# A change to a kernel

A Trainium2 kernel in raw Bass. Each change is traced through the code before it is run; then its result is given, and at the end why.

## The inputs

From the reference program:

~~~python
D_MODEL = 1024
BATCH = 1
SEQ = 256
DEPTH = 2
N_HEADS = 8
N_KV_HEADS = 2
HEAD_DIM = 64
ATTN_WIDTH = N_HEADS * HEAD_DIM
KV_WIDTH = N_KV_HEADS * HEAD_DIM
WINDOW = 128
BLOCK = 128
ROPE_DIM = HEAD_DIM // 4
ROPE_THETA = 500000.0
CONV_WIDTH = D_MODEL - ATTN_WIDTH
CONV_K = 3
MIX_WIDTH = ATTN_WIDTH + CONV_WIDTH
IN_WIDTH = ATTN_WIDTH + 2 * KV_WIDTH + 3 * CONV_WIDTH
SPLITS = (ATTN_WIDTH, ATTN_WIDTH + KV_WIDTH, ATTN_WIDTH + 2 * KV_WIDTH,
          ATTN_WIDTH + 2 * KV_WIDTH + CONV_WIDTH, ATTN_WIDTH + 2 * KV_WIDTH + 2 * CONV_WIDTH)
N_EXPERT_GROUPS = 4
EXPERTS_PER_GROUP = 8
N_EXPERTS = N_EXPERT_GROUPS * EXPERTS_PER_GROUP
TOP_K = 2
D_EXPERT = 512
MOE_BLOCK = 256
EPS = 1e-6
NEG_INF = -1e30
HEAD_DIM_2 = 128
ATTN_WIDTH_2 = N_HEADS * HEAD_DIM_2
IDX_HEADS = 16
IDX_DIM = 64
TOPK_MAX = 256
Q_BLOCK = 128
D_RNN = 1408
RNN_BLOCKS = 16
RNN_BLOCK_DIM = D_RNN // RNN_BLOCKS
CONV_WIDTH_2 = 4
LRU_C = 8.0
ROPE_THETA_2 = 10000.0
NORM_EPS = 1e-6
def setup_inputs(seed=0):
    out = dict(first_inputs(seed))
    for name, value in second_inputs(seed + 1).items():
        if name != "x":
            out[name + "_2"] = value
    return out
def setup_inputs(seed=0):
    import zlib
    import numpy as np
    out = dict(_drawn_inputs(seed))
    spreads = {}
    factors = {'attn_sink': 8.0,
     'norm_conv_out': 3.192,
     'b_router_group': 6.436,
     'b_router_expert': 4.127,
     'norm_g_2': 2.76,
     'conv_b_2': 3.291,
     'b_rg_2': 8.0,
     'b_ig_2': 8.0,
     'final_g_2': 2.78}
    for name, (base, spread) in spreads.items():
        noise = np.random.default_rng([zlib.crc32(name.encode()), seed]).standard_normal(out[name].shape)
        drawn = base * np.exp(spread * noise) if base else spread * noise
        out[name] = __import__('jax').numpy.asarray(drawn.astype(out[name].dtype))
    for name, factor in factors.items():
        out[name] = (out[name] * factor).astype(out[name].dtype)
    return out
~~~

## The kernel

This version passes the check below. Parts that the changes do not touch are left out, as marked.

~~~python
from contextlib import ExitStack
import numpy as np
import concourse.bass as bass
from concourse import mybir
F32 = mybir.dt.float32
F32R = mybir.dt.float32r
I32 = mybir.dt.int32
BF16 = mybir.dt.bfloat16
ALU = mybir.AluOpType
ACT = mybir.ActivationFunctionType
AX = mybir.AxisListType
P = 128
SEQ = 256
NT = SEQ // P
D = 1024
KD = D // P
DEPTH = 2
EPS = 1e-6
# ... lines 19 to 37 left out
ID = 64
TOPK = min(256, SEQ // 4)
RNN = 1408
RT = RNN // P
# ... lines 42 to 51 left out
BETWEEN = 2 * DEPTH
SECOND = BETWEEN + 1
FINAL = SECOND + DEPTH
FFN_STAGES = [2 * _layer + 1 for _layer in range(DEPTH)]
RING = 6
BESIDE = 1
RING2 = 4
CHUNKS = 4
EXTRA = 2
SLOT_F = 4096
# ... lines 62 to 67 stand in the diff
NBP = len(BLOCK_PAIRS)
COLS = {}
_at = 0
# ... lines 71 to 82 left out
def psum_tiles():
    names = []
    for layer in range(DEPTH):
# ... lines 86 to 101 left out
    for layer in range(DEPTH):
        names += [("hT", SECOND + layer, 0), ("hT", SECOND + layer, 1)]
        names += [("rope", layer, 0), ("hT", SECOND + layer, 2), ("hT", SECOND + layer, 3), ("rope", layer, 1)]
        for c in range(2, 14, 2):
            names += [("rope", layer, c), ("rope", layer, c + 1), ("ropeT", layer, c - 2), ("ropeT", layer, c - 1)]
# ... lines 107 to 114 stand in the diff
        for h in range(HEADS):
            names += [("S2", layer, h + 1)] if h + 1 < HEADS else []
            names += [("PT2", layer, h)]
            names += [("ga", layer, h + 1)] if h + 1 < HEADS else []
            names += [("Y2", layer, h)]
        names += [("mb", layer, j) for j in range(8)]
# ... lines 121 to 126 stand in the diff
    def __init__(self, eng, own, base=None):
        self.eng, self.own, self.base, self.n, self.last = eng, own, base or {}, {}, None
    def value(self, sem):
# ... lines 130 to 139 left out
    def settle(self):
        if self.last is not None:
            self.eng.wait_ge(*self.last)
def program(nc, x_in, cols_in, rows_in, rope1_in, gains_in, router_in, w_in, w_out, w_gate, w_up, w_down,
            positions, w_in2, w_lru, w_oa, w_or, w_o, out):
    with ExitStack() as ctx:
        def sem(name):
            return ctx.enter_context(nc.semaphore(name))
        ring = ctx.enter_context(nc.sbuf_tensor("ring", [P, RING2, SLOT_F], F32))
        x = ctx.enter_context(nc.sbuf_tensor("x", [P, NT, D], F32))
        with nc.sbuf_tensor("h", [P, NT, D], F32) as h:
            pass
        h_others = ctx.enter_context(nc.sbuf_tensor("h_others", [P, 2, NT, D], BF16))
        with nc.sbuf_tensor("hT", [P, KD, SEQ], F32) as hT:
            pass
        act_hi = ctx.enter_context(nc.sbuf_tensor("act_hi", [P, KD, SEQ], F32R))
# ... lines 156 to 158 left out
        before = ctx.enter_context(nc.sbuf_tensor("before", [P, P], F32))
# ... lines 160 to 172 left out
        stat = ctx.enter_context(nc.sbuf_tensor("stat", [P, 64], F32))
# ... lines 174 to 178 left out
        with nc.sbuf_tensor("work", [P, WORK], F32) as work:
# ... lines 180 to 245 left out
        ui = carve("b2", RT, SEQ)
# ... lines 247 to 268 left out
        def over_work(*parts, kind=F32R):
            got, over = [], 0
            with ExitStack() as once:
                for name, at, *shape in parts:
                    if at > over:
                        once.enter_context(nc.sbuf_tensor(f"below_{name}", [P, at - over], F32))
# ... lines 275 to 277 left out
        ui_hi_rest, merged_lo_t, ui_lo, gated = over_work(("ui_hi_rest", 6 * SEQ, RT - KD, SEQ),
# ... lines 279 to 285 left out
        ctx.enter_context(nc.sbuf_tensor("under_work", [P, WORK], F32))
        with nc.sbuf_tensor("ring_tail", [P, RING - RING2, SLOT_F], F32) as ring_tail:
            pass
        w_hi = ctx.enter_context(nc.sbuf_tensor("w_hi", [P, CHUNKS, 512], F32R))
        w_lo = ctx.enter_context(nc.sbuf_tensor("w_lo", [P, CHUNKS, 512], F32R))
        stream = ctx.enter_context(nc.sbuf_tensor("stream", [P, KD, 2, SEQ], F32R))
        hT_hi, hT_lo = stream[:, :, 0], stream[:, :, 1]
# ... lines 293 to 306 left out
        sumsq_ready = sem("sumsq_ready")
        mean_ready = sem("mean_ready")
# ... lines 309 to 342 left out
        chunk_hi = sem("chunk_hi")
# ... lines 344 to 347 left out
        rnn_gated = sem("rnn_gated")
        root_ready = sem("root_ready")
        hidden_ready = sem("hidden_ready")
        relu_ready = sem("relu_ready")
# ... lines 352 to 360 left out
        merged_lo = sem("merged_lo")
        ui_hi_ready = sem("ui_hi_ready")
        ui_lo_ready = sem("ui_lo_ready")
        gated_hi = sem("gated_hi")
        gated_lo = sem("gated_lo")
        def bank(name):
            return banks[TILE[name] % BANKS]
# ... lines 368 to 371 left out
        def full(eng, name):
            eng.wait_ge(psum_full[TILE[name] % BANKS], uses(name))
        def emptied(eng, name):
            eng.wait_ge(psum_read[TILE[name] % BANKS], uses(name))
        def col(layer, name, k, rows_=slice(0, P)):
# ... lines 377 to 387 left out
        GATE_TILES = [("gc", 0), ("gc", 1), ("u", 0), ("u", 1)] + [z for beside in BESIDE_HEAD[:6] for z in beside]
        PIECE_OF = {"gc": 2, "u": 3, "gb": 4}
        MIX_CHUNKS = ([(0, k, 1, 0, 512, ("q", 1) if k == KD - 1 else None) for k in range(KD)]
# ... lines 391 to 435 left out
        PROPE, PXR, PV, PLRU, PGR, PGA, PMB, PMA, PO = 0, 7, 10, 12, 14, 17, 19, 27, 35
# ... lines 437 to 444 left out
        def arrive2(eng, layer, j):
            at = layer * NB2 + j
            kind, _, n = B2_PIECES[j]
            eng.wait_ge(w_loaded["b2"][at % RING2], 16 * (at // RING2 + 1))
            if kind == "lru":
                return ring[:, at % RING2, 0:n].rearrange("p (b n) -> p b n", n=P)
            return piece(at % RING2, RT if kind == "or" else KD, n)
        def arrived_words(eng, layer, j):
            arrive2(eng, layer, j)
            return ring[:, (layer * NB2 + j) % RING2]
        SPLIT = ([(PROPE + c // 2, ("rope", c + 1), KD * 512) for c in range(2, 12, 2)]
                 + [(PXR, ("xr", 3), KD * 512), (PXR + 1, ("xr", 7), KD * 512), (PXR + 2, ("xr", 10), KD * 384)]
                 + [(PV, ("v", 1), KD * 512), (PV + 1, ("v", 3), KD * 512)]
                 + [(PGR, ("gr", 3), KD * 512), (PGR + 1, ("gr", 7), KD * 512), (PGR + 2, ("gr", 10), KD * 384)]
                 + [z for pc in range(4) for z in ((PMB + 2 * pc, None, KD * 256),
                                                   (PMB + 2 * pc + 1, ("mb", 2 * pc + 1), RT * 256))]
# ... lines 461 to 463 left out
        QXR, QV, QGR, QPAIR = 5, 8, 10, 13
        PAIRS = 8
        QO = QPAIR + 2 * PAIRS
        def chunks_of(q):
            return KD if SPLIT[q][2] == KD * 384 else -(-SPLIT[q][2] // 512)
        CHUNK0 = [sum(chunks_of(z) for z in range(q)) for q in range(len(SPLIT) + 1)]
        MARKED0 = [sum(chunks_of(z) - (SPLIT[z][1] is not None) for z in range(q)) for q in range(len(SPLIT) + 1)]
        def chunk(layer, q, c):
            return layer * CHUNK0[-1] + CHUNK0[q] + c
        def chunk_left(eng, g):
            layer, r = divmod(g, CHUNK0[-1])
            q = next(z for z in range(len(SPLIT)) if r < CHUNK0[z + 1])
            c, tile = r - CHUNK0[q], SPLIT[q][1]
            if tile is not None and c == chunks_of(q) - 1:
                full(eng, (tile[0], layer, tile[1]))
            else:
                eng.wait_ge(chunk_used, layer * MARKED0[-1] + MARKED0[q] + c + 1)
        def chunk_words(words, q, c):
            n = SPLIT[q][2]
            return words[:, c * 512:min(c * 512 + 512, n)]
# ... lines 484 to 486 left out
        PER_PAIR = 6
# ... lines 488 to 655 left out
        def _(act):
# ... lines 657 to 661 left out
            def square(stage, t):
                S(act.activation(h[:, t], x[:, t], ACT.Square, accum_out=stat[:, t:t + 1]), sumsq_ready)
            def copy_hT(stage, *tiles):
                for j in tiles:
                    full(act, ("hT", stage, j))
                    act.copy(hT_part(j), bank(("hT", stage, j))[:].rearrange("p (a b) -> p a b", b=P)
                             ).then_inc(psum_read[TILE[("hT", stage, j)] % BANKS], 1)
            def empty(name, dst, src, func=ACT.Copy, **kw):
                full(act, name)
                act.activation(dst, src, func, **kw).then_inc(psum_read[TILE[name] % BANKS], 1)
# ... lines 672 to 681 left out
            for layer in range(DEPTH):
                def round_chunks(cs):
                    for c in cs:
                        src = mix_weights(act, layer, c)
                        if layer * NMC + c >= CHUNKS:
                            mix_left(act, layer, c)
                        act.copy(mix_part(w_hi, layer, c), src).then_inc(mix_hi, 1)
                def round_hT(j):
                    full(act, ("hT", 2 * layer, j))
                    act.copy(hT_hi[:, 4 * (j % 2):4 * (j % 2) + 4, j // 2 * P:(j // 2 + 1) * P],
                             bank(("hT", 2 * layer, j))[:].rearrange("p (a b) -> p a b", b=P)).then_inc(x_hi1, 1)
# ... lines 693 to 722 left out
                def exponentials(hh):
                    act.wait_ge(negmax, layer * HEADS + hh + 1)
                    st = stat[:, 16 + 8 * (hh % 2):24 + 8 * (hh % 2)]
                    for qb in range(NT):
                        S(act.activation(s1[:, hh % 2, qb], s1[:, hh % 2, qb], ACT.Exp, bias=st[:, 2 + qb:3 + qb],
                                         accum_out=st[:, 4 + qb:5 + qb]))
# ... lines 729 to 738 left out
                for hh in range(HEADS):
# ... lines 740 to 743 left out
                    for nm, j in BESIDE_HEAD[hh]:
# ... lines 745 to 752 left out
                        else:
                            half = done_tiles - len(GATE_TILES)
# ... lines 755 to 775 left out
                act.activation(stat[:, 40:42], stat[:, 38:40], ACT.Exp).then_inc(route_exp_out, 1)
                load_gain(2 * layer + 2)
                if layer == DEPTH - 1:
                    full(act, ("rank", layer, 0))
                    act.dma_start(gain_second, gains_in[SECOND]).then_inc(gain_second_loaded, 16)
                M = moe[layer]
                def turn(i, first):
                    def m_full(m):
                        act.wait_ge(M[f"full{4 + m % 4}"], i * PER_BANK + (m // 4 + 1))
# ... lines 785 to 788 left out
                    for p in range(4):
# ... lines 790 to 792 left out
                        act.copy(gathered(0), m_bank(m)[:]).then_inc(M[f"read{4 + m % 4}"], 1)
                        if first and layer == 0 and p == 1:
                            second_block_tables()
                        if first and p == 0:
                            for t in range(NT):
                                act.copy(h_thirds[0][:, t], h[:, t]).then_inc(M["part1"], 1)
                            for t in range(NT):
                                act.wait_ge(M["rest1"], NT)
                                act.copy(h_thirds[1][:, t], h_rest[:, t]).then_inc(M["part2"], 1)
# ... lines 802 to 810 left out
                        act.copy(hidT, m_bank(m)[:]).then_inc(M[f"read{4 + m % 4}"], 1)
# ... lines 812 to 817 left out
                turn(0, True)
                act.wait_ge(trips_ready, layer + 1)
# ... lines 820 to 825 stand in the diff
            for layer in range(DEPTH):
                stage = SECOND + layer
# ... lines 828 to 836 stand in the diff
                    emptied(act, ("hT", stage, j))
                act.copy(hT_hi, hT[:]).then_inc(hT_hi_ready, 1)
                def round_weights(q, k0, k1):
                    w = arrive2(act, layer, SPLIT[q][0])
                    for k in range(k0, k1):
                        g = chunk(layer, q, k)
                        if g >= CHUNKS:
                            chunk_left(act, g - CHUNKS)
                        act.copy(w_hi[:, g % CHUNKS, 0:w.shape[2]], w[:, k]).then_inc(chunk_hi, 1)
                def empty_ropeT(c):
                    name = ("ropeT", layer, c)
                    if c < 12:
                        dst = (qT, kT, iqT)[c // 4]
                        pc, t = (c % 4) // 2, c % 2
# ... lines 851 to 855 left out
                def empty_v(j):
                    pc, t = j // 2, j % 2
# ... lines 858 to 867 left out
                round_weights(QXR, CHUNKS, KD)
                for q in (QXR, QXR + 1, QXR + 2):
                    round_weights(q + 1, 0, CHUNKS)
                    for j in range(4 * (q - QXR), min(4 * (q - QXR) + 4, RT)):
# ... lines 872 to 887 stand in the diff
                for j in range(RT):
                    emptied(act, ("xr", layer, j))
                for part, js in enumerate((range(0, 5), range(5, 8), range(8, RT))):
                    for j in js:
# ... lines 892 to 908 left out
                def silu_gates(j):
                    if j >= 8:
                        act.wait_ge(rnn_gated, RT * layer + j - 7)
# ... lines 912 to 929 stand in the diff
                for j in range(8, RT):
                    silu_gates(j)
                exponentials2(0)
                gate(0)
                for hh in range(HEADS):
                    empty(("PT2", layer, hh), pT2[:, hh % 2], bank(("PT2", layer, hh))[:, 0:3 * P])
# ... lines 936 to 963 stand in the diff
                            emptied(act, (nm, layer, j - 2) if j >= 2 else ("mb", layer, 6 + j))
                        S(act.activation(s2.rearrange("p a b -> p (a b)")[:, (j % 2) * SEQ:(j % 2 + 1) * SEQ],
                                         bank((nm, layer, j))[:, 0:SEQ], ACT.Sigmoid), sig_ready)
                    if pair == 0:
                        for half in range(2):
                            act.wait_ge(attn_gated, 2 * layer + half + 1)
                            act.copy(gated[:, 0, 4 * half:4 * half + 4], qT[:, 4 * half:4 * half + 4]).then_inc(gated_hi, 1)
                    if nm == "ma":
                        round_merged(j0)
                        round_merged(j0 + 1)
                    if pair + 1 < PAIRS:
# ... lines 975 to 984 stand in the diff
            def mean_square(stage, t):
                dve.wait_ge(sumsq_ready, NT * stage + t + 1)
                dve.tensor_scalar(stat[:, 2 + t:3 + t], stat[:, t:t + 1], 1.0 / D, EPS, ALU.mult, ALU.add
                                  ).then_inc(mean_ready, 1)
            def root_known(stage, t):
                dve.wait_ge(rstd_ready, NT * stage + t + 1 + min((stage + 1) // 2, DEPTH))
            def scale_rows(stage, t, dst=h, k0=0, k1=KD):
                if stage == SECOND:
                    dve.wait_ge(gain_second_loaded, 16)
                else:
                    dve.wait_ge(gain_loaded, 16 * (stage + (stage < SECOND)))
                by_row = "p (q k) -> p q k"
                into, of, by = dst[:, t], x[:, t], gain_second if stage == SECOND else gain[:]
                if stage in FFN_STAGES:
                    into = into.rearrange("p (k q) -> p q k", k=KD)[:, :, k0:k1]
                    of, by = of.rearrange(by_row, k=KD)[:, :, k0:k1], by.rearrange(by_row, k=KD)[:, :, k0:k1]
                S(dve.scalar_tensor_tensor(out=into, in0=of, scalar=stat[:, 4 + t:5 + t], in1=by,
                                           op0=ALU.mult, op1=ALU.mult), h_ready if k1 == KD else None)
            def normalise(stage, t, dst=h):
                mean_square(stage, t)
                root_known(stage, t)
                scale_rows(stage, t, dst)
            def last_hT(stage):
                name = ("hT", stage, 3)
                full(dve, name)
                dve.tensor_copy(hT_part(3), bank(name)[:].rearrange("p (a b) -> p a b", b=P)
                                ).then_inc(psum_read[TILE[name] % BANKS], 1)
# ... lines 1012 to 1062 left out
            def rest_of_chunks(layer, cs):
                for c in cs:
                    src = mix_weights(dve, layer, c)
# ... lines 1066 to 1068 left out
            def first_mixer(layer):
                stage = 2 * layer
                for j in range(4):
                    name, part = ("hT", stage, j), (slice(4 * (j % 2), 4 * (j % 2) + 4), slice(j // 2 * P, (j // 2 + 1) * P))
                    dve.wait_ge(x_hi1, 4 * layer + j + 1)
                    dve.tensor_tensor(hT_lo[:, part[0], part[1]], bank(name)[:].rearrange("p (a b) -> p a b", b=P),
                                      hT_hi[:, part[0], part[1]], ALU.subtract).then_inc(psum_read[TILE[name] % BANKS], 1)
# ... lines 1076 to 1301 left out
            def experts(layer):
# ... lines 1303 to 1325 left out
                def turn(i, cur, nxt, first):
# ... lines 1327 to 1332 left out
                    for p in range(4):
# ... lines 1334 to 1364 left out
                        for hf in range(2):
# ... lines 1366 to 1369 left out
                            dve.scalar_tensor_tensor(out=y_lo[:, cs], in0=m_bank(m)[:], scalar=slot_gate, in1=y_hi[:, cs],
                                                     op0=ALU.mult, op1=ALU.subtract).then_inc(M[f"read{4 + m % 4}"], 1)
# ... lines 1372 to 1385 left out
            def second(layer):
# ... lines 1387 to 1393 left out
                dve.tensor_tensor(hT_lo, hT[:], hT_hi, ALU.subtract).then_inc(hT_lo_ready, 1)
                for c in range(14):
# ... lines 1396 to 1400 left out
                    half = HD2 // 2 if c < 8 else ID // 2
                    t0 = 0 if c < 8 else HD2 // 2
                    nh = 512 // (2 * half) if c < 12 else 1
                    src = bank(name)[:, 0:nh * 2 * half].rearrange("p (h s d) -> p h s d", h=nh, s=2)
# ... lines 1405 to 1443 left out
                def rest_of_weights(q, k0, k1):
                    w = arrive2(dve, layer, SPLIT[q][0])
                    n = w.shape[2]
                    for k in range(k0, k1):
                        g = chunk(layer, q, k)
                        dve.wait_ge(chunk_hi, g + 1)
                        dve.tensor_tensor(w_lo[:, g % CHUNKS, 0:n], w[:, k], w_hi[:, g % CHUNKS, 0:n], ALU.subtract
                                          ).then_inc(chunk_lo, 1)
                for j in range(12):
                    name = ("dots", layer, j)
                    dve.wait_ge(relu_ready, 12 * layer + j + 1)
                    for piece_ in range(4 if j < 4 else 2):
                        if j < 4:
                            hd = 8 * (j // 2) + 2 * piece_ + j % 2
                            acc, src, qb = wk[:, 0, 0:P], bank(name)[:, piece_ * P:(piece_ + 1) * P], 0
                        else:
                            jj = j - 4
                            hd = 4 * (jj // 2) + 2 * piece_ + jj % 2
                            acc, src, qb = wk[:, 0, P:], bank(name)[:, piece_ * SEQ:(piece_ + 1) * SEQ], 1
# ... lines 1463 to 1490 left out
                for part, js in enumerate((slice(0, 5), slice(5, 8), slice(8, RT))):
                    emptied(dve, ("gates", layer, js.stop - 1))
                    if part == 2:
                        rest_of_weights(QGR, CHUNKS, KD)
                    S(dve.tensor_tensor(ui[:, js], ui[:, js], xc[:, js], ALU.mult))
                    S.settle()
# ... lines 1497 to 1521 stand in the diff
                    b = hh % 2
                    full(dve, name)
                    if hh >= 2:
                        full(dve, ("PT2", layer, hh - 2))
# ... lines 1526 to 1545 left out
                def rest_of_words(q, c0=0, c1=None):
                    words = arrived_words(dve, layer, SPLIT[q][0])
                    for c in range(c0, chunks_of(q) if c1 is None else c1):
                        g = chunk(layer, q, c)
                        dve.wait_ge(chunk_hi, g + 1)
                        src = chunk_words(words, q, c)
                        n = src.shape[1]
                        dve.tensor_tensor(w_lo[:, g % CHUNKS, 0:n], src, w_hi[:, g % CHUNKS, 0:n], ALU.subtract
                                          ).then_inc(chunk_lo, 1)
# ... lines 1555 to 1560 stand in the diff
                    gated_hidden(j)
                for hh in range(HEADS):
# ... lines 1563 to 1584 stand in the diff
                        if nm == "mb":
                            S.marks(dve.tensor_tensor(merged[:, j], sig[j % 2], bank(name)[:, SEQ:], ALU.mult),
                                    psum_read[TILE[name] % BANKS], uses(name))
# ... lines 1588 to 1593 left out
                    if pair == 0:
                        for half in range(2):
                            hs = slice(4 * half, 4 * half + 4)
                            dve.wait_ge(gated_hi, 2 * layer + half + 1)
                            dve.tensor_tensor(gated[:, 1, hs], qT[:, hs], gated[:, 0, hs], ALU.subtract).then_inc(gated_lo, 1)
                    if nm == "ma":
                        rest_of_merged(j0)
                        rest_of_merged(j0 + 1)
                    if pair + 1 < PAIRS:
# ... lines 1603 to 1618 stand in the diff
            S(dve.tensor_scalar(causal[:, 2 * P:], before[:], NEG, None, ALU.mult))
            S.settle()
            for layer in range(DEPTH):
# ... lines 1622 to 1630 left out
        def _(pe):
            def claim(name):
                if TILE[name] >= BANKS:
                    pe.wait_ge(psum_read[TILE[name] % BANKS], uses(name) - 1)
            def done(mm, name):
                mm.then_inc(psum_full[TILE[name] % BANKS], 1)
            def keep_clock(name, n):
                claim(name)
                for _ in range(n):
                    pe.matmul(bank(name)[:, 0:P], zeros[:], ones[:], start=True, stop=True)
            def turn_h(stage, t, idle=0):
                if idle > 0:
                    after_experts = stage == SECOND or (stage > 0 and stage % 2 == 0)
                    keep_clock(next(("hT", stage, j) for j in range(2 * t, 4)
                                    if not after_experts or TILE[("hT", stage, j)] % BANKS >= MOE_BANKS), idle)
                pe.wait_ge(h_ready, NT * stage + t + 1)
                for j in (2 * t, 2 * t + 1):
                    name = ("hT", stage, j)
                    claim(name)
                    for k in range(4):
# ... lines 1651 to 1658 stand in the diff
                    mm = pe.matmul(bank(name)[:, 0:n], hT[:, k, t * P:(t + 1) * P], w[:, k, 0:n],
                                   start=(k == 0), stop=(k == KD - 1))
                done(mm, name)
# ... lines 1662 to 1675 left out
            for layer in range(DEPTH):
                def split_chunk(dst, x_hi, x_lo, c, kk, first, last):
                    hi, lo = mix_part(w_hi, layer, c)[:, kk], mix_part(w_lo, layer, c)[:, kk]
# ... lines 1679 to 1683 left out
                def query_half(half, t):
                    for k in range(half * KD // 2, (half + 1) * KD // 2):
                        chunk_made(k)
                        ts = slice(t * P, (t + 1) * P)
# ... lines 1688 to 1703 left out
                for c in range(4):
                    chunk_made(MC_KV + c)
                    for t in range(NT):
                        ts = slice(t * P, (t + 1) * P)
# ... lines 1708 to 1715 left out
                def gate_tile(nm, j):
# ... lines 1717 to 1719 left out
                    for half, c in enumerate(gate_chunks(GATE_TILES.index((nm, j)))):
                        chunk_made(c)
                        for kk in range(KD // 2):
                            k = half * KD // 2 + kk
                            hi, lo = mix_part(w_hi, layer, c)[:, kk], mix_part(w_lo, layer, c)[:, kk]
# ... lines 1725 to 1733 left out
                for j in range(3):
                    name = ("qkT", layer, j)
                    claim(name)
                    for k in range(2):
                        for t in range(NT):
                            src = (qkv[:, t, (2 * j + k) * P:(2 * j + k + 1) * P] if j < 2 else
# ... lines 1740 to 1754 left out
                def mixer_out(i):
                    hf, t, part = OUT1[i]
                    name = ("out1", layer, i)
                    claim(name)
                    ts = slice(t * P, (t + 1) * P)
# ... lines 1760 to 1960 left out
            for layer in range(DEPTH):
# ... lines 1962 to 2003 left out
                def split_pair(pair, hi, lo, val_ready):
                    nm, j0 = ("mb", 2 * pair) if pair < 4 else ("ma", 2 * pair - 8)
                    names = [(nm, layer, j0), (nm, layer, j0 + 1)]
                    for name in names:
                        claim(name)
                    for part in range(2):
                        q = QPAIR + 2 * pair + part
                        x_hi, x_lo = (hT_hi, hT_lo) if part == 0 else (hi, lo)
                        if part == 1:
                            pe.wait_ge(*val_ready)
                        nk = SPLIT[q][2] // 256
                        for c in range(chunks_of(q)):
                            g = chunk(layer, q, c)
                            pe.wait_ge(chunk_lo, g + 1)
                            for k in range(2 * c, min(2 * c + 2, nk)):
                                for f in range(2):
                                    dst = bank(names[f])[:, part * SEQ:(part + 1) * SEQ]
                                    fs = slice((k % 2) * 256 + f * P, (k % 2) * 256 + (f + 1) * P)
                                    kw = dict(stop=(k == nk - 1), skip_group_check=True)
                                    hi_k, lo_k = x_hi(k) if callable(x_hi) else x_hi[:, k], x_lo[:, k]
                                    pe.matmul(dst, w_hi[:, g % CHUNKS, fs], hi_k, start=(k == 0), **kw)
                                    pe.matmul(dst, w_hi[:, g % CHUNKS, fs], lo_k, start=False, **kw)
                                    mm = pe.matmul(dst, w_lo[:, g % CHUNKS, fs], hi_k, start=False, **kw)
                                    if part == 1 and k == nk - 1:
# ... lines 2028 to 2056 stand in the diff
                        split_product(c // 2 - 1)
                    else:
                        w = arrive2(pe, layer, PROPE + 6)
                        for t in range(NT):
                            by_token(("rope", layer, c + t), w, P, t)
                    turn_rope(c - 2)
                    turn_rope(c - 1)
                turn_rope(12)
# ... lines 2065 to 2074 stand in the diff
                    cnt, w_ = (4, P) if j < 4 else (2, SEQ)
                    for k in range(cnt):
                        for odd in range(2):
# ... lines 2078 to 2080 left out
                                hd, qb = 4 * ((j - 4) // 2) + 2 * k + odd, 1
                            r = slice(64 * odd, 64 * odd + 64)
                            mm = pe.matmul(bank(names[odd])[:, k * w_:(k + 1) * w_], iqT[r, hd // 2, qb * P:(qb + 1) * P],
# ... lines 2084 to 2090 stand in the diff
                for j in range(RT):
                    name = ("gates", layer, j)
                    claim(name)
# ... lines 2094 to 2117 left out
                for hh in range(HEADS):
# ... lines 2119 to 2133 left out
                    pe.matmul(bank(yn)[:, 0:SEQ], vv[:, 0, hs], pT2[:, b, 0:SEQ], start=True, stop=False)
                    done(pe.matmul(bank(yn)[:, P:SEQ], vv[:, 1, hs], pT2[:, b, 2 * P:], start=False, stop=True), yn)
                pe.wait_ge(rnn_gated, RT * (layer + 1))
# ... lines 2137 to 2147 stand in the diff
    whole = np.zeros((RNN, RNN), w.dtype)
    for b in range(RB):
        whole[b * RBD:(b + 1) * RBD, b * RBD:(b + 1) * RBD] = w[b]
# ... lines 2151 to 2189 left out
~~~

## The check

Each version is built for the chip and then run in the instruction-level simulator with its race detector on. The run must end, and the outputs must be finite and agree with the reference within bounds. A version can fail by a data race, a semaphore race, a deadlock, NaN or inf, wrong values, a read of memory that it has not written, or a refusal by the build. The simulator fills memory that was never written with NaN and refuses most reads of bytes that still belong to an earlier tile.

## Change 1, to the kernel above

~~~diff
--- before.py
+++ after.py
@@ -62,6 +62,7 @@
 BANKS = 8
 IDLE_START, IDLE_EXPERTS, IDLE_BETWEEN, IDLE_ROUTER, IDLE_PICKS = 11, 16, 36, 22, 4
 IDLE_ROWS, IDLE_FIRST = 4, 8
+IDLE_LAYER = 6
 MOE_BANKS = 4
 BLOCK_PAIRS = [(j, i) for j in range(RT) for i in range(RT)
                if i * P < -(-(j + 1) * P // RBD) * RBD and (i + 1) * P > (j * P // RBD) * RBD]
@@ -107,8 +108,9 @@
         names += [("ropeT", layer, 12), ("ropeT", layer, 13)]
         names += [("xr", layer, j) for j in range(RT)]
         names += [("v", layer, j) for j in range(2)]
-        names += [("dots", layer, j) for j in range(12)]
+        names += [("dots", layer, j) for j in range(6)]
         names += [("v", layer, j) for j in range(2, 4)]
+        names += [("dots", layer, j) for j in range(6, 12)]
         names += [("gates", layer, j) for j in range(RT)]
         names += [("gr", layer, j) for j in range(RT)]
         names += [("S2", layer, 0), ("ga", layer, 0)]
@@ -121,6 +123,8 @@
         names += [("ma", layer, j) for j in range(8)]
         names += [("out2", layer, j) for j in range(4)]
     return {name: n for n, name in enumerate(names)}
+BY_CHUNK = [(k, t) for k in range(KD) for t in range(NT)]
+ROWS_LAST = BY_CHUNK[0:NT * CHUNKS] + [(k, t) for t in range(NT) for k in range(CHUNKS, KD)]
 TILE = psum_tiles()
 assert len(TILE) == max(TILE.values()) + 1
 class Steps:
@@ -820,6 +824,9 @@
                 more = act.value_load(trips_i[0:1, 1:2], min_val=GROUPS - 1, max_val=GROUPS * ROUNDS - 1)
                 with act.Fori(0, more) as j:
                     turn(j + 1, False)
+            def square_rest(layer, t):
+                emptied(act, ("out2", layer, 2 + t))
+                S(act.activation(h[:, t, 512:], x[:, t, 512:], ACT.Square, accum_out=stat[:, t:t + 1]), sumsq_ready)
             for t in range(NT):
                 act.wait_ge(moe[DEPTH - 1]["x_ready"], t + 1)
                 square(BETWEEN, t)
@@ -828,9 +835,9 @@
                 for t in range(NT):
                     if layer == 0:
                         act.wait_ge(h_ready, NT * BETWEEN + t + 1)
+                        square(stage, t)
                     else:
-                        emptied(act, ("out2", layer - 1, 2 + t))
-                    square(stage, t)
+                        square_rest(layer - 1, t)
                     copy_hT(stage, *((0, 1) if t == 0 else (2,)))
                 load_gain(stage + 1)
                 for j in range(4):
@@ -872,16 +879,21 @@
                         full(act, ("xr", layer, j))
                         act.copy(xr[:, j, TAPS2 - 1:], bank(("xr", layer, j))[:, 0:SEQ]).then_inc(xr_half, 1)
                     round_weights(q + 1, CHUNKS, KD)
+                def relu_dots(*js):
+                    for j in js:
+                        name = ("dots", layer, j)
+                        full(act, name)
+                        act.activation(bank(name)[:], bank(name)[:], ACT.Relu).then_inc(relu_ready, 1)
+                relu_dots(0, 1)
                 round_weights(QV + 1, 0, CHUNKS)
                 empty_v(0)
                 empty_v(1)
-                for j in range(12):
-                    name = ("dots", layer, j)
-                    full(act, name)
-                    act.activation(bank(name)[:], bank(name)[:], ACT.Relu).then_inc(relu_ready, 1)
+                relu_dots(2, 3, 4, 5)
                 round_weights(QV + 1, CHUNKS, KD)
+                relu_dots(6, 7, 8, 9)
                 empty_v(2)
                 empty_v(3)
+                relu_dots(10, 11)
                 act.wait_ge(roped2, 14 * (layer + 1))
                 round_weights(QGR, 0, CHUNKS)
                 act.wait_ge(decay_ready, 1)
@@ -912,18 +924,31 @@
                     elif j == 4:
                         act.wait_ge(topk_done, layer + 1)
                     empty(("gr", layer, j), gate_words[:, j % 8], bank(("gr", layer, j))[:, 0:SEQ], ACT.Silu)
-                for q in (QGR, QGR + 1):
-                    if q > QGR:
-                        round_weights(q + 1, 0, CHUNKS)
-                    for j in range(4 * (q - QGR), 4 * (q - QGR) + 4):
-                        silu_gates(j)
-                    round_weights(q + 1, CHUNKS, KD)
+                round_weights(QGR + 1, CHUNKS, KD)
+                for j in range(4):
+                    silu_gates(j)
+                round_weights(QGR + 2, 0, CHUNKS)
+                for j in range(4, 8):
+                    silu_gates(j)
+                round_weights(QGR + 2, CHUNKS, KD)
                 def exponentials2(hh):
                     act.wait_ge(negmax2, layer * HEADS + hh + 1)
                     st = stat[:, 16 + 8 * (hh % 2):24 + 8 * (hh % 2)]
                     b = hh % 2
                     S(act.activation(s2[:, b, 0:P], s2[:, b, 0:P], ACT.Exp, bias=st[:, 2:3], accum_out=st[:, 4:5]))
                     S(act.activation(s2[:, b, P:], s2[:, b, P:], ACT.Exp, bias=st[:, 3:4], accum_out=st[:, 5:6]), exps2)
+                def round_words(q, c0=0, c1=None):
+                    words = arrived_words(act, layer, SPLIT[q][0])
+                    for c in range(c0, chunks_of(q) if c1 is None else c1):
+                        g = chunk(layer, q, c)
+                        chunk_left(act, g - CHUNKS)
+                        src = chunk_words(words, q, c)
+                        act.copy(w_hi[:, g % CHUNKS, 0:src.shape[1]], src).then_inc(chunk_hi, 1)
+                def round_hidden(part):
+                    act.wait_ge(rnn_gated, RT * (layer + 1))
+                    dst, src = ((ui_hi_rest[:], ui[:, KD:]), (act_hi[:, 0:CHUNKS], ui[:, 0:CHUNKS]),
+                                (act_hi[:, CHUNKS:], ui[:, CHUNKS:KD]))[part]
+                    act.copy(dst, src).then_inc(ui_hi_ready, 1)
                 act.wait_ge(hidden_ready, layer + 1)
                 def gate(hh):
                     empty(("ga", layer, hh), ga_all[:, hh], bank(("ga", layer, hh))[:, 0:SEQ])
@@ -936,28 +961,23 @@
                     if hh + 1 < HEADS:
                         exponentials2(hh + 1)
                         gate(hh + 1)
-                def round_words(q, c0=0, c1=None):
-                    words = arrived_words(act, layer, SPLIT[q][0])
-                    for c in range(c0, chunks_of(q) if c1 is None else c1):
-                        g = chunk(layer, q, c)
-                        chunk_left(act, g - CHUNKS)
-                        src = chunk_words(words, q, c)
-                        act.copy(w_hi[:, g % CHUNKS, 0:src.shape[1]], src).then_inc(chunk_hi, 1)
+                    if 2 <= hh < 4:
+                        round_words(QPAIR, 2 * (hh - 2), 2 * (hh - 2) + 2)
+                    elif hh >= 5:
+                        round_hidden(hh - 5)
                 def round_merged(k):
                     act.wait_ge(merged_ready, KD * layer + k + 1)
                     act.copy(act_hi[:, k], merged[:, k]).then_inc(merged_hi, 1)
-                round_words(QPAIR)
-                act.wait_ge(rnn_gated, RT * (layer + 1))
-                act.copy(act_hi[:], ui[:, 0:KD]).then_inc(ui_hi_ready, 1)
-                act.copy(ui_hi_rest[:], ui[:, KD:]).then_inc(ui_hi_ready, 1)
                 round_words(QPAIR + 1)
                 emptied(act, ("ga", layer, HEADS - 1))
                 for half in range(2):
+                    if half == 1:
+                        round_words(QPAIR + 2, 0, 1)
                     g = ga_all[:, 4 * half:4 * half + 4]
                     S(act.activation(g, g, ACT.Silu), silu_ga)
                 for pair in range(PAIRS):
                     nm, j0 = ("mb", 2 * pair) if pair < 4 else ("ma", 2 * pair - 8)
-                    round_words(QPAIR + 2 * pair + 2, 0, CHUNKS)
+                    round_words(QPAIR + 2 * pair + 2, 1 if pair == 0 else 0, CHUNKS)
                     for j in (j0, j0 + 1):
                         full(act, (nm, layer, j))
                         if pair > 0:
@@ -975,10 +995,14 @@
                         round_words(QPAIR + 2 * pair + 3)
                     else:
                         round_words(QO, CHUNKS)
-                        round_words(QO + 1)
+                        round_words(QO + 1, 0, CHUNKS)
+                        for t in range(NT):
+                            emptied(act, ("out2", layer, t))
+                            S(act.activation(h[:, t, 0:512], x[:, t, 0:512], ACT.Square, accum_out=stat[:, 8 + t:9 + t]),
+                              sumsq_ready)
+                        round_words(QO + 1, CHUNKS)
             for t in range(NT):
-                emptied(act, ("out2", DEPTH - 1, 2 + t))
-                square(FINAL, t)
+                square_rest(DEPTH - 1, t)
         @block.vector
         def _(dve):
             S = Steps(dve, own_dve)
@@ -1497,25 +1521,23 @@
                     dve.wait_ge(kept_ready, 3 * layer + part + 1)
                     S(dve.scalar_tensor_tensor(out=ui[:, js], in0=ra[:, js], scalar=1.0, in1=ui[:, js],
                                                op0=ALU.add, op1=ALU.mult))
-                rest_of_weights(QGR + 1, 0, CHUNKS)
+                rest_of_weights(QGR + 1, 0, KD)
                 S.settle()
                 dve.wait_ge(root_ready, layer + 1)
                 S(dve.tensor_tensor(ui, ui, tanh_a, ALU.mult))
-                rest_of_weights(QGR + 1, CHUNKS, KD)
+                rest_of_weights(QGR + 2, 0, CHUNKS)
                 S.settle()
                 for j in range(RT):
-                    if j == RT // 2:
-                        rest_of_weights(QGR + 2, 0, CHUNKS)
+                    if j == 3:
+                        rest_of_weights(QGR + 2, CHUNKS, CHUNKS + 2)
+                    elif j == 5:
+                        rest_of_weights(QGR + 2, CHUNKS + 2, KD)
                     S(dve.tensor_tensor_scan(xc[:, j], ra[:, j], ui[:, j], 0.0, ALU.mult, ALU.add),
                       hidden_ready if j == RT - 1 else None)
-                rest_of_weights(QGR + 2, CHUNKS, KD)
                 gate_words = roped.rearrange("p a b -> p (a b)").rearrange("p (a b) -> p a b", a=8)
                 def gated_hidden(j):
                     emptied(dve, ("gr", layer, j))
                     S(dve.tensor_tensor(ui[:, j], xc[:, j], gate_words[:, j % 8], ALU.mult), rnn_gated)
-                S.settle()
-                for j in range(3):
-                    gated_hidden(j)
                 def logits(hh):
                     name = ("S2", layer, hh)
                     st = stat[:, 16 + 8 * (hh % 2):24 + 8 * (hh % 2)]
@@ -1555,6 +1577,14 @@
                 def rest_of_merged(k):
                     dve.wait_ge(merged_hi, KD * layer + k + 1)
                     dve.tensor_tensor(merged_lo_t[:, k], merged[:, k], act_hi[:, k], ALU.subtract).then_inc(merged_lo, 1)
+                def rest_of_hidden(part):
+                    ks, hi = ((slice(KD, RT), ui_hi_rest[:]), (slice(0, CHUNKS), act_hi[:, 0:CHUNKS]),
+                              (slice(CHUNKS, KD), act_hi[:, CHUNKS:]))[part]
+                    dve.wait_ge(ui_hi_ready, 3 * layer + part + 1)
+                    dve.tensor_tensor(ui_lo[:, ks], ui[:, ks], hi, ALU.subtract).then_inc(ui_lo_ready, 1)
+                S.settle()
+                for j in range(3):
+                    gated_hidden(j)
                 logits(0)
                 weights(0)
                 for j in range(3, RT):
@@ -1563,22 +1593,24 @@
                     if hh + 1 < HEADS:
                         logits(hh + 1)
                         weights(hh + 1)
-                    else:
-                        rest_of_words(QPAIR)
+                    if 3 <= hh < 5:
+                        rest_of_words(QPAIR, 2 * (hh - 3), 2 * (hh - 3) + 2)
                     attended(hh)
-                for part, (ks, hi) in enumerate(((slice(0, KD), act_hi[:]), (slice(KD, RT), ui_hi_rest[:]))):
-                    dve.wait_ge(ui_hi_ready, 2 * layer + part + 1)
-                    dve.tensor_tensor(ui_lo[:, ks], ui[:, ks], hi, ALU.subtract).then_inc(ui_lo_ready, 1)
+                    if hh >= 6:
+                        rest_of_hidden(hh - 6)
+                rest_of_hidden(2)
                 rest_of_words(QPAIR + 1)
                 S.settle()
                 for half in range(2):
+                    if half == 1:
+                        rest_of_words(QPAIR + 2, 0, 1)
                     dve.wait_ge(silu_ga, 2 * layer + half + 1)
                     y = qT[:, 4 * half:4 * half + 4]
                     S(dve.tensor_tensor(y, y, ga_all[:, 4 * half:4 * half + 4], ALU.mult), attn_gated)
                 sig = [s2.rearrange("p a b -> p (a b)")[:, b * SEQ:(b + 1) * SEQ] for b in range(2)]
                 for pair in range(PAIRS):
                     nm, j0 = ("mb", 2 * pair) if pair < 4 else ("ma", 2 * pair - 8)
-                    rest_of_words(QPAIR + 2 * pair + 2, 0, CHUNKS)
+                    rest_of_words(QPAIR + 2 * pair + 2, 1 if pair == 0 else 0, CHUNKS)
                     for j in (j0, j0 + 1):
                         name = (nm, layer, j)
                         dve.wait_ge(sig_ready, layer * 16 + 2 * pair + j - j0 + 1)
@@ -1603,16 +1635,36 @@
                         rest_of_words(QPAIR + 2 * pair + 3)
                     else:
                         rest_of_words(QO, CHUNKS)
-                        rest_of_words(QO + 1)
-                for i in range(4):
+                        rest_of_words(QO + 1, 0, CHUNKS)
+                def add_out(i):
                     name = ("out2", layer, i)
                     pc, t = i // 2, i % 2
                     full(dve, name)
                     xs = x[:, t, pc * 512:(pc + 1) * 512]
                     S.marks(dve.tensor_tensor(xs, bank(name)[:], xs, ALU.add), psum_read[TILE[name] % BANKS], uses(name))
-                    if pc == 1:
-                        S.settle()
-                        normalise(stage + 1, t)
+                def mean_of_halves(t):
+                    dve.wait_ge(sumsq_ready, NT * (stage + 1) + NT * layer + NT + t + 1)
+                    dve.scalar_tensor_tensor(out=stat[:, 2 + t:3 + t], in0=stat[:, t:t + 1], scalar=1.0 / D,
+                                             in1=stat[:, 8 + t:9 + t], op0=ALU.mult, op1=ALU.add).then_inc(mean_ready, 1)
+                for t in range(NT):
+                    add_out(t)
+                rest_of_words(QO + 1, CHUNKS)
+                dve.wait_ge(sumsq_ready, NT * (stage + 1) + NT * layer + NT)
+                S(dve.tensor_scalar(stat[:, 8:10], stat[:, 8:10], 1.0 / D, EPS, ALU.mult, ALU.add))
+                add_out(2)
+                S.settle()
+                mean_of_halves(0)
+                if layer + 1 == DEPTH:
+                    add_out(3)
+                    S.settle()
+                root_known(stage + 1, 0)
+                scale_rows(stage + 1, 0)
+                if layer + 1 < DEPTH:
+                    add_out(3)
+                    S.settle()
+                mean_of_halves(1)
+                root_known(stage + 1, 1)
+                scale_rows(stage + 1, 1)
             S(dve.tensor_scalar(slot_number, iota_f[:], 1.0, None, ALU.add))
             S(dve.tensor_scalar(causal[:, 0:P], before[:], NEG, None, ALU.mult))
             S(dve.memset(causal[:, P:2 * P], 0.0))
@@ -1651,8 +1703,9 @@
                         f = 4 * (j % 2) + k
                         mm = pe.transpose(bank(name)[:, k * P:(k + 1) * P], h[:, t, f * P:(f + 1) * P], ident[:])
                     done(mm, name)
-                for j in (2 * t, 2 * t + 1):
-                    emptied(pe, ("hT", stage, j))
+                if stage < SECOND:
+                    for j in (2 * t, 2 * t + 1):
+                        emptied(pe, ("hT", stage, j))
             def by_token(name, w, n, t):
                 claim(name)
                 for k in range(KD):
@@ -2028,29 +2081,45 @@
                                         done(mm, names[f])
                             if part == 0 or c < chunks_of(q) - 1:
                                 mm.then_inc(chunk_used, 1)
-                def split_product(q, ready=None, x_hi=hT_hi, x_lo=hT_lo):
+                def split_product(q, ready=None, x_hi=hT_hi, x_lo=hT_lo, order=BY_CHUNK):
                     nm, last = SPLIT[q][1]
                     names = [(nm, layer, last - 1), (nm, layer, last)]
-                    for name in names:
-                        claim(name)
-                    for k in range(KD):
+                    if order[0][0] == 0:
+                        for name in names:
+                            claim(name)
+                    for k, t in order:
                         g = chunk(layer, q, k)
                         pe.wait_ge(chunk_lo, g + 1)
                         if ready is not None:
                             pe.wait_ge(ready, KD * layer + k + 1)
-                        for t in range(NT):
-                            dst, ts = bank(names[t])[:], slice(t * P, (t + 1) * P)
-                            pe.matmul(dst, x_hi[:, k, ts], w_hi[:, g % CHUNKS], start=(k == 0), stop=False)
-                            pe.matmul(dst, x_lo[:, k, ts], w_hi[:, g % CHUNKS], start=False, stop=False)
-                            mm = pe.matmul(dst, x_hi[:, k, ts], w_lo[:, g % CHUNKS], start=False, stop=(k == KD - 1))
-                            if k == KD - 1:
-                                done(mm, names[t])
-                        if k < KD - 1:
+                        dst, ts = bank(names[t])[:], slice(t * P, (t + 1) * P)
+                        pe.matmul(dst, x_hi[:, k, ts], w_hi[:, g % CHUNKS], start=(k == 0), stop=False)
+                        pe.matmul(dst, x_lo[:, k, ts], w_hi[:, g % CHUNKS], start=False, stop=False)
+                        mm = pe.matmul(dst, x_hi[:, k, ts], w_lo[:, g % CHUNKS], start=False, stop=(k == KD - 1))
+                        if k == KD - 1:
+                            done(mm, names[t])
+                        elif t == NT - 1:
                             mm.then_inc(chunk_used, 1)
-                w = arrive2(pe, layer, PROPE)
-                for t in range(NT):
-                    turn_h(SECOND + layer, t, IDLE_BETWEEN if layer == 0 and t == 0 else 0)
-                    by_token(("rope", layer, t), w, 512, t)
+                def first_product(t, k0, k1):
+                    name, w = ("rope", layer, t), arrive2(pe, layer, PROPE)
+                    if k0 == 0:
+                        claim(name)
+                    for k in range(k0, k1):
+                        if k % 4 == 0:
+                            emptied(pe, ("hT", SECOND + layer, 2 * t + k // 4))
+                        mm = pe.matmul(bank(name)[:], hT[:, k, t * P:(t + 1) * P], w[:, k], start=(k == 0), stop=(k == KD - 1))
+                    if k1 == KD:
+                        done(mm, name)
+                if layer == 0:
+                    keep_clock(("hT", SECOND, next(j for j in range(4) if TILE[("hT", SECOND, j)] % BANKS >= MOE_BANKS)),
+                               IDLE_BETWEEN)
+                else:
+                    keep_clock(("hT", SECOND + layer, 0), IDLE_LAYER)
+                turn_h(SECOND + layer, 0)
+                first_product(0, 0, 6)
+                turn_h(SECOND + layer, 1)
+                first_product(0, 6, KD)
+                first_product(1, 0, KD)
                 pe.wait_ge(hT_lo_ready, layer + 1)
                 for c in range(2, 14, 2):
                     if c < 12:
@@ -2065,10 +2134,7 @@
                 turn_rope(13)
                 for q in range(3):
                     split_by_feature(QXR + q, 4 * q, min(4 * q + 4, RT))
-                split_product(QV)
-                for c in range(8, 14):
-                    emptied(pe, ("ropeT", layer, c))
-                for j in range(0, 12, 2):
+                def indexer_dots(j):
                     names = [("dots", layer, j), ("dots", layer, j + 1)]
                     for n_ in names:
                         claim(n_)
@@ -2084,7 +2150,19 @@
                                            ikT[r, 0:w_], start=True, stop=True)
                             if k == cnt - 1:
                                 done(mm, names[odd])
-                split_product(QV + 1)
+                first_chunks, last_chunks = BY_CHUNK[0:NT * CHUNKS], BY_CHUNK[NT * CHUNKS:]
+                split_product(QV, order=first_chunks)
+                for c in range(8, 14):
+                    emptied(pe, ("ropeT", layer, c))
+                indexer_dots(0)
+                split_product(QV, order=last_chunks)
+                indexer_dots(2)
+                indexer_dots(4)
+                split_product(QV + 1, order=first_chunks)
+                indexer_dots(6)
+                indexer_dots(8)
+                split_product(QV + 1, order=last_chunks)
+                indexer_dots(10)
                 wr, wi = arrive2(pe, layer, PLRU), arrive2(pe, layer, PLRU + 1)
                 for j in range(RT):
                     emptied(pe, ("xr", layer, j))
@@ -2137,11 +2215,11 @@
                 def ui_hi(k):
                     return act_hi[:, k] if k < KD else ui_hi_rest[:, k - KD]
                 for pair in range(4):
-                    split_pair(pair, ui_hi, ui_lo, (ui_lo_ready, 2 * layer + 2))
+                    split_pair(pair, ui_hi, ui_lo, (ui_lo_ready, 3 * layer + 3))
                 for pair in range(4, PAIRS):
                     split_pair(pair, gated[:, 0], gated[:, 1], (gated_lo, 2 * layer + 2))
                 split_product(QO, merged_lo, act_hi, merged_lo_t)
-                split_product(QO + 1, merged_lo, act_hi, merged_lo_t)
+                split_product(QO + 1, merged_lo, act_hi, merged_lo_t, ROWS_LAST)
 def _columns(v):
     return v.reshape(-1, P).T
 def _block_diagonal(w):
~~~

### Trace

1. Hunks in order.
 - Constant `IDLE_LAYER`.
 - `psum_tiles`: v 2,3 move between dots 5 and dots 6.
 - `BY_CHUNK`, `ROWS_LAST`.
 - ACT: `square_rest` (h, x, stat, `sumsq_ready`); relu order against v; silu and chunk order; `round_words` inside the heads; `round_hidden` in three parts (`ui_hi_rest`, `act_hi`, `ui_hi_ready`); one chunk of QPAIR+2 early; half squares into stat 8,9.
 - DVE: QGR+1 and QGR+2 rests moved; `rest_of_hidden`; QPAIR rests in the heads; `add_out`, `mean_of_halves`.
 - PE: `emptied` in `turn_h` limited to `stage < SECOND`; ordered `split_product`; `first_product`; interleaved dots; wait `3 * layer + 3`.

2. PSUM order. With v0 in bank b, the new list gives v1 b+1, dots 0-5 b+2..b+7, v2 b, v3 b+1, dots 6-9 b+2..b+5, dots 10,11 b+6,b+7, gates0 b. PE claims v0,v1; dots 0,1; 2-5; v2,v3; 6-9; 10,11: the same order. The open v groups sit in banks of their own, so a dots matmul with `start=True` cannot clear their bits. The Trainium skill's PSUM page limits that clearing to the bank of the output.

3. Can that interleave block? ACT runs relu 0,1, then rounds QV+1 chunks 0..3, which needs QV 4..7 used; PE does those right after `indexer_dots(0)`. Then ACT empties v0,v1 and runs relu 2..5. PE claims v2,v3 against those empties. ACT rounds QV+1 4..7 after PE marks 0..3, before dots 6. Dots 6,7 claim against the DVE read of dots 0,1, whose relu is done. Relu 6..9 follows, then the last v chunks, `empty_v(2)`, and relu 10,11. No cycle between ACT and PE.

4. The last QV+1 chunks now need `chunk_lo` before dots 10. Which instruction supplies it? `rest_of_weights` is defined immediately ahead of the DVE dots loop, yet QXR and QV needed their rests before dots 0 in the passing version, so those rests are made elsewhere. The QV+1 rest is in lines left out (488-655, 1405-1443 or 1463-1490). Were it after DVE's dots 11, it would deadlock. The printed lines do not say it is; this stays a risk.

5. `split_product` marks. BY_CHUNK is (0,0),(0,1)...(7,1). `chunk_used` rises at t=1 for k=0..6, seven per product, as `MARKED0` counts. Split calls claim only when the order begins at k=0; the second half continues the groups with `start=False`. `ROWS_LAST` ends (4..7, t=0), (4..7, t=1); chunks 4..7 fill all four w slots at once and none beyond them is needed. Out2 row 0 is done at (7,0), row 1 at (7,1); `chunk_left` of chunk 7 waits for the latter. Closed.

6. First products. PE order is hT0, hT1, rope0 k 0..5, hT2, hT3, rope0 k 6,7, rope1, matching the names. k=0 waits for hT 0, k=4 for hT 1, and k=6,7 are behind that wait in PE order. For t=1, k=0 and k=4 wait for hT 2 and 3. Stages below SECOND keep their waits. The idle matmuls claim their bank before writing, and the tile is written again by the transposes on the same engine.

7. Gate chunks. ACT rounds QGR+1 4..7 before silu 0. PE needs banks for gr 4..7, whose earlier tiles are gates 7..10, not gr 0..3, so no silu is required. DVE's `rest_of_weights(QGR+1, 0, KD)` gives 0..3 first, PE marks them, ACT rounds the rest. QGR+2 0..3 follow silu 0..3, and DVE takes them before the scans. Chunks 4..7 are wanted at scan 3 and 5, after silu 4..7, which waits for `topk_done`; its producer is not printed. Rounding does not wait for `hidden_ready`. Closed on the printed part.

8. Heads. ACT rounds QPAIR 0,1 at hh=2 and 2,3 at hh=3; DVE takes them at 3 and 4. They need QGR+2 4..7 consumed, before S2 traffic ends. `round_hidden` runs parts 0,1,2 at hh=5,6,7 and DVE parts 0,1 at 6,7, then 2. `ui_hi_ready` values are 3*layer+1..3; PE waits for `ui_lo_ready` 3 then 6. `rnn_gated` reaches RT*(layer+1) before DVE's head loop, so ACT's wait ends.

9. Is `act_hi` safe early? It follows the released hT space, which ga products may still read. Part 1 is written at hh=6 after `gate(7)`, and `empty` waits `full` for ga 7, the last such tile. `ui_hi_rest` and `ui_lo` lie over work; their neighbours are left out, so their overlap cannot be followed.

10. QPAIR+2 chunk 0: four chunks in QPAIR and six in QPAIR+1 make its predecessor QPAIR+1 chunk 2. PE uses that once DVE has made ui_lo part 2 and the QPAIR+1 rests, both before DVE's `rest_of_words(QPAIR + 2, 0, 1)`. Pair 0 then begins at chunk 1, so nothing is rounded twice.

11. Sumsq counts. Stages 0..5 give 12. Layer 0 halves give 14, and DVE waits 2*6+0+2=14. Rests give 15,16; the wait is 12+0+2+t+1=15,16. Layer 1 halves reach 18 and DVE waits 14+2+2=18; rests wait 19,20. All sole increments are ACT's, in order.

12. Arithmetic: stat 8,9 become half/D+EPS, then stat t /D is added: (a+b)/D+EPS, EPS once. Does DVE read its own stat 8 stale? `S.settle()` after `add_out(2)` waits on a later DVE instruction, so the scale has completed. ACT's square of columns 0:512 waits `emptied` out2 t; columns 512: wait out2 2+t. h[:,0] is rewritten by `scale_rows` only after sumsq 15.

13. Tail order, layer 0: row 0 is scaled before `add_out(3)`, so ACT's `copy_hT(0,1)` gets h_ready and then `square_rest(0,1)` finds out2 3 emptied. Layer 1 adds 3 first; ACT has no copy between. ACT waits for out2 0,1 before rounding QO+1 4..7, while DVE adds 0,1 before asking for them. Both resolve.

14. Every printed count and order closes. The riskiest new accesses are the early `ui_hi_rest`/`ui_lo` writes over work and the `chunk_lo` for QV+1; the `act_hi` write is closed by `full` of ga 7 inside `gate(7)`. The forecast is a pass, with reserve for the unseen lines.

Verdict before the run: it passes the check (chance of passing: 68 in 100).

### Result

The version passed the check. It also gave the right result on a Trainium2 chip.

## Why change 1 passed

A near version failed with a data race:

~~~text
RaceCondition: Single-core race (core 0)
WRITE(act_hi) without proper synchronization with prior op READ(hT) which is PE instruction #5915, but this WRITE is only synchronized with PE instructions through #5907.
Prior Instruction I-12338 :  PE Matmult wait:S[psum_read_1]>=26 out=[dt.float32@bank1_set:[[512, 128], [1, 256]]] in=[dt.float32@hT_set:[[2048, 128], [1, 256]], dt.float32@ring_set+4480:[[16384, 128], [1, 128]]] start_tensor_calc=True stop_tensor_calc=False tile_size=(128, 128) tile_position=(0, 0) 
[cut]
~~~

From that version to this one (the hunks that bear on the fault; 2 others are left out):

~~~diff
--- before.py
+++ after.py
@@ -947,6 +947,6 @@
                 def round_hidden(part):
                     act.wait_ge(rnn_gated, RT * (layer + 1))
-                    dst, src = ((act_hi[:, 0:CHUNKS], ui[:, 0:CHUNKS]), (act_hi[:, CHUNKS:], ui[:, CHUNKS:KD]),
-                                (ui_hi_rest[:], ui[:, KD:]))[part]
+                    dst, src = ((ui_hi_rest[:], ui[:, KD:]), (act_hi[:, 0:CHUNKS], ui[:, 0:CHUNKS]),
+                                (act_hi[:, CHUNKS:], ui[:, CHUNKS:KD]))[part]
                     act.copy(dst, src).then_inc(ui_hi_ready, 1)
                 act.wait_ge(hidden_ready, layer + 1)
@@ -962,8 +962,8 @@
                         exponentials2(hh + 1)
                         gate(hh + 1)
-                    if 1 <= hh < 4:
-                        round_hidden(hh - 1)
-                    elif 4 <= hh < 6:
-                        round_words(QPAIR, 2 * (hh - 4), 2 * (hh - 4) + 2)
+                    if 2 <= hh < 4:
+                        round_words(QPAIR, 2 * (hh - 2), 2 * (hh - 2) + 2)
+                    elif hh >= 5:
+                        round_hidden(hh - 5)
                 def round_merged(k):
                     act.wait_ge(merged_ready, KD * layer + k + 1)
~~~

The easiest place to break is the early ACT write of `act_hi`. The block `with nc.sbuf_tensor("hT", ...) as hT: pass` releases its space before `act_hi` is allocated, so the two share bytes. The message shows a matmul still reading `hT` as float32; the lines of the `ga` products are left out, but they are the likely readers.

In this version `round_hidden(hh - 5)` runs for `hh >= 5`. Part 0 writes `ui_hi_rest` at hh=5. Part 1, the first `act_hi` write, comes at hh=6, after `gate(7)`. That gate's `empty` does `full(act, name)` on `("ga", layer, 7)`, the last `ga` tile. Part 2 follows at hh=7. Matmuls complete in program order by the Trainium skill's TensorE page, so this wait covers every earlier `hT` read.

The near version called `round_hidden(hh - 1)` from hh=1, with `act_hi[:, 0:CHUNKS]` as part 0, when ACT had waited only through `gate(2)`. The message reports WRITE(act_hi) against a READ(hT) by PE #5915, with synchronization only through #5907. That read, a starting matmul of 256 columns against 128 ring columns, is likely from `("ga", layer, 3)`.

The rule is the code's overlay of the two tensors, with the need for order shown by the message.

The trace in hindsight. Step 9 decided the case: it asked whether `act_hi` is safe early and closed it with `gate(7)` and the `full` on ga 7. That is the exact place where the near version raced.

The recounts hold: predecessor chunk 2 of QPAIR+1 in step 10, and the `sumsq_ready` values 14, 15, 16, 18, 19, 20 in step 11.

Step 4 (who makes the QV+1 rests), step 7 (the producer of `topk_done`) and the `ui_hi_rest` and `ui_lo` part of step 9 rested on left-out lines. The simulator pass settles those doubts for the simulator, and the chip run gave the right result.

To carry over. When a change moves a write earlier into a buffer allocated over a released one, find the last reader under the old name and check that the writer has already waited for that reader's last tile, not just the current one.
